# A change to a kernel

A Trainium2 kernel in raw Bass. Each change is traced through the code before it is run; then its result is given, and at the end why.

## The inputs

From the reference program:

~~~python
D_MODEL = 1024
BATCH = 1
SEQ = 512
DEPTH = 1
HEAD_DIM = 64
ATT_SLOTS = 8
DIL_PATTERNS = ((128, 1), (512, 4), (2048, 16))
N_DIL = 3
ATT_SUBHEADS = ATT_SLOTS * N_DIL
ATT_BLOCK = 128
ATT_Q = ATT_SUBHEADS * HEAD_DIM
ATT_KV = ATT_SLOTS * HEAD_DIM
ALIBI_MAX_EXP = 8.0
CONV_CH = 512
CONV_K = 31
MLSTM_HEADS = 4
MLSTM_DH = 128
MLSTM_W = MLSTM_HEADS * MLSTM_DH
MLSTM_CONV_K = 4
MLSTM_CHUNK = 128
N_BRANCH = 3
N_GROUPS_MOE = 4
EXPERTS_PER_GROUP = 8
N_EXPERTS = N_GROUPS_MOE * EXPERTS_PER_GROUP
TOP_K = 2
D_EXPERT = 256
MOE_BLOCK = 128
PLE_DIM = 256
EPS = 1e-6
SPLITS = (ATT_Q, ATT_KV, ATT_KV, 2 * CONV_CH, MLSTM_W, MLSTM_W, MLSTM_W, MLSTM_W,
          MLSTM_HEADS, MLSTM_HEADS, N_BRANCH * D_MODEL)
D_IN = sum(SPLITS)
SPLIT_IDX = tuple(int(c) for c in np.cumsum(SPLITS)[:-1])
kernel_name = "hybrid_dilated_conv_mlstm_hmoe"
~~~

The reference program's inputs, by name, type and shape:

~~~text
x: float32 [1, 512, 1024]
p: float32 [1, 1, 512, 256]
g_mix: float32 [1, 1024]
w_in: float32 [1, 1024, 8712]
conv_w: float32 [1, 31, 512]
conv_b: float32 [1, 512]
conv_ln_g: float32 [1, 512]
conv_ln_b: float32 [1, 512]
mlstm_conv_w: float32 [1, 4, 1024]
mlstm_conv_b: float32 [1, 1024]
mlstm_i_bias: float32 [1, 4]
mlstm_f_bias: float32 [1, 4]
w_br_att: float32 [1, 512, 1024]
w_br_conv: float32 [1, 512, 1024]
w_br_mlstm: float32 [1, 512, 1024]
w_out: float32 [1, 1024, 1024]
g_ffn: float32 [1, 1024]
w_router_g: float32 [1, 1024, 4]
b_router_g: float32 [1, 4]
w_router_e: float32 [1, 1024, 32]
b_router_e: float32 [1, 32]
w_exp_gate: float32 [1, 32, 1024, 256]
w_exp_up: float32 [1, 32, 1024, 256]
w_exp_down: float32 [1, 32, 256, 1024]
g_ple: float32 [1, 1024]
w_ple_gate: float32 [1, 1024, 1024]
w_ple_proj: float32 [1, 256, 1024]
g_final: float32 [1024]
~~~

## The kernel

This version passes the check below. Parts that the changes do not touch are left out, as marked.

~~~python
from contextlib import ExitStack
import numpy as np
import concourse.bass as bass
from concourse import mybir
F32 = mybir.dt.float32
F32R = mybir.dt.float32r
I32 = mybir.dt.int32
ALU = mybir.AluOpType
ACT = mybir.ActivationFunctionType
AXX = mybir.AxisListType.X
P = 128
D = 1024
SEQ = 512
T = SEQ // P
KD = D // P
# ... lines 16 to 45 left out
for _name, _n in (("ident", P), ("upper", P), ("ones", P), ("mean", P), ("causal", P),
# ... lines 47 to 51 left out
NCONST = _at
G_MIX, G_FFN, G_PLE, CONV_W, CONV_B, LN_G, LN_B, MCONV, EPS_COL, IF_BIAS, NCHAN = (
    0, 8, 16, 24, 148, 152, 156, 160, 200, 201, 202)
def constants():
# ... lines 56 to 60 left out
    put("ident", row == col)
# ... lines 62 to 86 left out
def build(nc, x, consts, chan, g_mix, r_bias, g_final, w_cm, w_tm, w_if, w_gate, w_branch, w_out,
          w_router, w_expert, w_pg, w_pp, pT, out):
    expert_rows = nc.dram_tensor("expert_rows", [2 * SEQ, D], F32, kind="Internal").ap()
    x2_rows = nc.dram_tensor("x2_rows", [SEQ, D], F32, kind="Internal").ap()
    bound_rows = nc.dram_tensor("bound_rows", [4 * SEQ], F32, kind="Internal").ap()
    with ExitStack() as ctx:
# ... lines 93 to 96 left out
        def sem(name):
            return ctx.enter_context(nc.semaphore(name))
        x_sb = sb("x_sb", [P, T, D])
        hT = sb("hT", [P, KD, SEQ])
        mT = sb("mT", [P, KD, SEQ])
        cst = sb("cst", [P, NCONST])
# ... lines 103 to 107 left out
        x_parts = parts_in("x_parts", "x_sb", [P, T * D])
# ... lines 109 to 117 left out
        def const(name, rows=P):
            at, n = _C[name]
            return cst[0:rows, at:at + n]
        ident, ones = const("ident"), const("ones")
# ... lines 122 to 165 left out
        xn = Place(4).take(T, D)
        gmix_row = Place(33).take(D)
# ... lines 168 to 180 left out
        ple_rows = [Place(at, memory).take(D) for at, memory in ((16, yflat), (20, yflat), (16, arena), (20, arena))]
        x_flat = x_sb[:, :, :].rearrange("p t d -> p (t d)")
        hT_flat = hT[:, :, :].rearrange("p k s -> p (k s)")
        up_w = [Place(16).take(4096), yflat[:, 0:4096]] + [Place(at).take(4096) for at in (48, 88, 0, 64)] + [hT_flat]
        down_w = [Place(32).take(2048), yflat[:, 4096:6144]] + [Place(at).take(2048) for at in (40, 112, 104)]\
            + [x_flat[:, 0:2 * D], x_flat[:, 2 * D:4 * D]]
# ... lines 187 to 195 left out
        work = cst[:, 5 * P:5 * P + 1792]
        xT = [work[:, b * 512:(b + 1) * 512].rearrange("p (k h s) -> p k h s", k=KD // 2, h=2) for b in range(2)]
        h_high, h_low = mT_parts, hT_parts
        wtm_high = x_parts[:, 0:3 * D].rearrange("p (k c) -> p k c", k=KD)
        w_if_high = x_parts[:, 0:KD * 36].rearrange("p (k c) -> p k c", k=KD)
        w_if_low_parts = Place(16, low_parts).take(KD, 36)
        cm_high = [cm_high_b, x_parts[:, 3 * D:4 * D]]
        gate_high = [x_parts[:, br * D:(br + 1) * D] for br in range(3)]
# ... lines 204 to 208 left out
        wb_high = [x_parts[:, 3 * D:3 * D + 512], x_parts[:, 3 * D + 512:4 * D], Place(30, y_parts).take(4 * P)]
# ... lines 210 to 212 left out
        pple_w = hT_flat[:, 0:2 * D].rearrange("p (k d) -> p k d", k=2)
        p_in = hT_flat[:, 2 * D:2 * D + 2 * SEQ].rearrange("p (k s) -> p k s", k=2)
        junk1, junk3 = bias_flat[:, 0:D], Place(72).take(D)
        junk2 = nc.alloc_sbuf_tensor_at("junk2", [P, 512], mybir.dt.bfloat16, offset=offset_of["cst"] + 4 * (5 * P + 1536))[:, :]
# ... lines 217 to 221 left out
        sg6 = Place(76).take(2, D)
        pl = Place(96)
        yk01, yk23 = pl.take(2, 2, D), Place(56).take(2, 2, D)
        yk = [yk01[:, 0], yk01[:, 1], yk23[:, 0], yk23[:, 1]]
        gfin_sb = Place(84).take(D)
# ... lines 227 to 230 left out
        x2_halves = x2_rows.rearrange("s (h c) -> (s h) c", h=2)
        expert_halves = expert_rows.rearrange("s (h c) -> (s h) c", h=2)
        GU, HT, Y, HIT, HIT_WEIGHT, OVER_HIT = (MM, S_1), S_4, (OUT, S_16), PA, S_16, PB
# ... lines 234 to 271 left out
        nmx = small[:, 38:40]
        den = small[:, 40:48]
        rden = small[:, 48:56]
        ucol = sb("ucol", [P, T, 4])
        ecol = sb("ecol", [P, T, 4])
        square_halves, mean_halves = small[:, 58:62], small[:, 62:66]
        last_mean = (small[:, 56:57], small[:, 57:58], ss4[:, T - 1:T])
        LAST_COLUMNS = (slice(0, 512), slice(512, 768), slice(768, D))
        slope_now = sb("slope_now", [P, 6])
        md = sb("md", [P, 2, T])
        x_loaded = [sem(f"x_loaded{t}") for t in range(T)]
        chan_loaded = sem("chan_loaded")
        ident_loaded = sem("ident_loaded")
        consts_loaded = sem("consts_loaded")
        w_if_then_down_loaded = sem("w_if_then_down_loaded")
        params_loaded = sem("params_loaded")
        cell_set = sem("cell_set")
        x_squared = sem("x_squared")
        rooted = sem("rooted")
        ln_root = sem("ln_root")
        dve_step = sem("dve_step")
# ... lines 293 to 299 stand in the diff
        gates_step = sem("gates_step")
        picked = sem("picked")
        routing_mm = sem("routing_mm")
        x2_spilled = sem("x2_spilled")
        prefix_ready = sem("prefix_ready")
        columns_read = sem("columns_read")
        bound_moved = sem("bound_moved")
        matrix_then_down_loaded = [sem(f"matrix_then_down_loaded{s}") for s in range(4)]
        cm_done = sem("cm_done")
        rounded = sem("rounded")
        h_rounded = sem("h_rounded")
        h_split = sem("h_split")
        cm_split = sem("cm_split")
        tm_split = sem("tm_split")
        gate_split = sem("gate_split")
        branch_rounded = sem("branch_rounded")
        branch_split = sem("branch_split")
        y_rounded = sem("y_rounded")
        y_split = sem("y_split")
        tm_loaded = sem("tm_loaded")
        tm_done = sem("tm_done")
# ... lines 321 to 395 left out
        rows_loaded = [sem(f"rows_loaded{t}") for t in range(T)]
# ... lines 397 to 403 left out
        pg_sig = sem("pg_sig")
        x4_ready = sem("x4_ready")
        x4_squared = sem("x4_squared")
        out_ready = sem("out_ready")
        stored = sem("stored")
        N_PARAMS = 2
        TM_AFTER = 6
        CONV_IN_UNIT = (15, 18, 21, 23, 25, 27, 29, 30, 31)
        CONV_LAST_ROUND = (15, 20, 25, 29, 31, 31, 31, 31, 31)
        OVER_KNOWN = 10
        SCATTERED = NEXP // ROWS * 16
        CM_ORDER = 8
        WO_ROUNDED = ROUNDS * (CM_ORDER + 1) + 3 * KD
        MERGED_ROUNDED, WO_REST_ROUNDED, PG_ROUNDED = (WO_ROUNDED + q * KD for q in (1, 2, 3))
        WO_SPLIT, MERGED_SPLIT, WO_REST_SPLIT, PG_SPLIT = (3 * KD + q * KD for q in range(4))
        MEMORY, ATTENTION = 0, 1
        takes_wait = sb("takes_wait", [1, 4])
        block = ctx.enter_context(nc.Block())
        @block.sync
        def _(sp):
            sp.dma_start(chn[:, :], chan).then_inc(chan_loaded, 16)
# ... lines 425 to 431 stand in the diff
                sp.dma_start(wcm[:, n % 4, :], w_cm[r, n, :, :]).then_inc(matrix_then_down_loaded[n % 4], 16)
            column_weights(0, 0)
            sp.dma_start(w_if_low, w_if.rearrange("p (k c) -> p k c", k=KD)).then_inc(w_if_then_down_loaded, 16)
            for n in range(1, 4):
                column_weights(0, n)
            sp.dma_start(cst[:, P:], consts[:, P:]).then_inc(consts_loaded, 16)
            for dst, src in ((r_b[:, :], r_bias.partition_broadcast(P)), (wr_sb[:, :, :], w_router)):
                sp.dma_start(dst, src).then_inc(params_loaded, 16)
            def token_weights(r):
                sp.wait_ge(if_projected, 1)
                sp.dma_start(wtm, w_tm[r, :, :, :]).then_inc(tm_loaded, 16)
            column_weights(0, 4)
            token_weights(0)
            column_weights(0, 5)
            sp.wait_ge(prefix_ready, 6)
            sp.dma_start(bound_rows.rearrange("(h s) -> h s", h=4), rows[0:4, 2, :]).then_inc(bound_moved, 16)
            column_weights(0, 6)
            sp.wait_ge(bound_moved, 16)
            sp.dma_start(mb.rearrange("p h s -> p (h s)"), bound_rows.partition_broadcast(P)).then_inc(bound_moved, 16)
            column_weights(0, 7)
            for r in range(1, ROUNDS):
# ... lines 453 to 471 left out
            def up_weights_in_halves(n):
                for half in range(2):
                    part = slice(half * 2048, (half + 1) * 2048)
# ... lines 475 to 483 left out
            for t in range(T):
                if t == T - 1:
                    sp.wait_ge(branch_done, 3 * KD - 1)
                sp.dma_start(x_sb[:, t, :], x[t * P:(t + 1) * P, :]).then_inc(x_loaded[t], 16)
            down_weights(RING)
            up_weights(6)
            sp.wait_ge(merged, FREE + KD)
            for n in range(2):
                up_weights(n)
                down_weights(n)
            down_weights(2)
            down_weights(RING + 1)
            sp.wait_ge(x2_mm, T)
            up_weights(2)
            up_weights(3)
            def store_x2(t):
                sp.wait_ge(x2_ready, T + t + 1 + (t == T - 1))
                sp.dma_start(x2_rows[t * P:(t + 1) * P, :], x_sb[:, t, :]).then_inc(x2_spilled, 16)
            for t in range(T - 1):
                store_x2(t)
                if t == 1:
                    sp.wait_ge(x2_spilled, 2 * 16)
                    sp.wait_ge(x2_squared, T + 2)
# ... lines 507 to 518 stand in the diff
            for n in range(RING, NEXP):
                if DOWN_RING <= n < IN_ORDER:
                    sp.wait_ge(down_done, n + 1 - DOWN_RING)
                    down_weights(n)
                sp.wait_ge(up_done, n + 1 - RING)
                up_weights(n)
                if n > IN_ORDER:
                    sp.wait_ge(down_done, n - DOWN_RING)
                    down_weights(n - 1)
            sp.wait_ge(down_done, NEXP - DOWN_RING)
            down_weights(NEXP - 1)
            def x2_row_back(t):
                sp.dma_start(x_sb[:, t, :], x2_rows[t * P:(t + 1) * P, :]).then_inc(rows_loaded[t], 16)
            sp.wait_ge(up_done, 28)
            sp.dma_start(pple_w, w_pp).then_inc(pw_loaded, 16)
            sp.dma_start(p_in, pT).then_inc(pw_loaded, 16)
            sp.dma_start(pg_w[0], w_pg[0, :, :]).then_inc(pg_loaded[0], 16)
            sp.wait_ge(down_done, 29)
            sp.dma_start(pg_w[1], w_pg[1, :, :]).then_inc(pg_loaded[1], 16)
            for t in range(2):
                x2_row_back(t)
            sp.wait_ge(routed, 1)
            n_over = sp.value_load(ctl[0:1, 0:1], min_val=0, max_val=MAX_OVER)
            for b in range(ROWS):
                sp.wait_ge(rows_scattered[b], SCATTERED)
            with sp.If(n_over > 0):
                with sp.Fori(0, MAX_OVER) as j:
                    with sp.If(j < n_over):
                        sp.wait_ge(down_done, NEXP + j)
                        e = sp.value_load(ctl[0:1, bass.ds(j + 1, 1)], min_val=0, max_val=NEXP - 1)
                        sp.dma_start(up_w[3], w_expert[e, :, 0:4096]).then_inc(ov_w, 16)
                        sp.dma_start(down_w[3], w_expert[e, :, 4096:6144]).then_inc(ov_w, 16)
                sp.wait_ge(ov_all, 1)
            for t in range(T):
# ... lines 553 to 559 stand in the diff
                for k in range(2):
                    sp.dma_start(yk[t][:, k, :],
                                 expert_rows[k * SEQ + t * P:k * SEQ + (t + 1) * P, :]).then_inc(rows_loaded[t], 16)
                if t == 1:
                    sp.dma_start(gfin_sb, g_final.partition_broadcast(P)).then_inc(params_loaded, 16)
            for t in range(T - 1):
                sp.wait_ge(out_ready, t + 1)
                sp.dma_start(out[t * P:(t + 1) * P, :], x_sb[:, t, :]).then_inc(stored, 16)
            sp.wait_ge(x4_ready, T)
            sp.dma_start(out[(T - 1) * P:T * P, 0:512], x_sb[:, T - 1, 0:512]).then_inc(stored, 16)
            sp.wait_ge(out_ready, T)
            sp.dma_start(out[(T - 1) * P:T * P, 512:D], x_sb[:, T - 1, 512:D]).then_inc(stored, 16)
            sp.wait_ge(stored, (T + 1) * 16)
        @block.scalar
        def _(act):
            roots = [0]
            def root(dst, total, squared, count):
                roots[0] += 1
                act.wait_ge(squared, count)
                act.activation(dst, total, ACT.Sqrt, scale=1.0 / D, bias=chn[:, EPS_COL:EPS_COL + 1]).then_inc(rooted, 1)
# ... lines 580 to 582 left out
            for t in range(T):
# ... lines 584 to 586 left out
                act.activation(junk1, x_sb[:, t, :], ACT.Square, accum_out=ss[:, t:t + 1]).then_inc(x_squared, 1)
# ... lines 588 to 802 left out
                            round_gate((dt + 1) % 2, b)
                    if br == 0 and dt:
                        round_branch(dt, 2)
                    if br and dt and dt < KD - 1:
                        round_branch(dt + 1, br - 1)
                if dt == 0:
                    for br in range(2):
                        round_branch(1, br)
            for dt in range(KD):
                merged_rounding(dt)
            act.wait_ge(branch_done, 3 * KD)
            wo_rounding(1, 0, KD)
            for i in range(2 * T):
                t, total = i % T, (square_halves, ss2)[i // T]
                act.wait_ge(x2_ready, i + 1 + (i == 2 * T - 1))
                if i:
                    act.wait_ge(x2_squared, i)
                act.activation(junk2, x_sb[:, t, i // T * 512:(i // T + 1) * 512], ACT.Square,
                               accum_out=total[:, t:t + 1]).then_inc(x2_squared, 1)
                if i >= T:
                    act.wait_ge(x2_squared, i + 1)
# ... lines 824 to 829 stand in the diff
            act.activation(per[:, 0, 0, :], per[:, 0, 1, :], ACT.Exp).then_inc(act_step, 1)
            def gate_sigmoid(n, b2):
                act.wait_ge(up_done, n + 1)
                act.activation(sgx[b2], GU[b2][:, 0:P], ACT.Sigmoid, scale=table_w(1, n)).then_inc(gate_sig, 1)
            def hidden_copy(n, b2):
                act.wait_ge(h_turned, n + 1)
                act.activation(hx[b2], HT[:, 0:P].rearrange("p (j s) -> p j s", j=2), ACT.Copy).then_inc(hx_ready, 1)
            def scale_rows(n, b2, slot, scattered):
                act.wait_ge(down_done, n + 1)
                if scattered is not None:
                    act.wait_ge(rows_scattered[slot], scattered)
                act.activation(yr[slot], Y[b2][:, :], ACT.Copy, scale=table_w(0, n)).then_inc(y_scaled, 1)
            act.wait_ge(table_ready, 2)
            def round_pg(k):
                b, part = k // 4, slice(k % 4 * D, (k % 4 + 1) * D)
                if k % 4 == 0:
                    act.wait_ge(pg_loaded[b], 16)
                act.activation(pg_high[b][:, part], pg_w[b][:, part], ACT.Copy,
                               scale=chn[:, G_PLE + k:G_PLE + k + 1]).then_inc(rounded, 1)
            for n in range(NEXP + 1):
                if n:
# ... lines 851 to 881 left out
            for t in range(T):
# ... lines 883 to 887 left out
                act.activation(junk3, x_sb[:, t, :], ACT.Square, accum_out=ss3[:, t:t + 1]).then_inc(x3_squared, 1)
            root(rr3, ss3, x3_squared, T)
            act.wait_ge(tail_rstd, 1)
            for t in range(T - 1):
# ... lines 892 to 903 left out
                act.activation(sg6[:, t % 2], x_sb[:, t, :], ACT.Square, accum_out=ss4[:, t:t + 1]).then_inc(x4_squared, 1)
                root(rr4[:, t:t + 1], ss4[:, t:t + 1], x4_squared, t + 1)
            for piece, cols in enumerate(LAST_COLUMNS):
# ... lines 907 to 909 left out
                act.activation(sg6[:, 1, cols], (S_1, S_4, PA)[piece][:, 0:cols.stop - cols.start],
# ... lines 911 to 916 left out
            act.activation(x_sb[:, T - 1, 0:512], ple_rows[T - 1][:, 0:512], ACT.Copy, scale=rr4[:, T - 1:T]).then_inc(x4_ready, 1)
        @block.tensor
        def _(pe):
            def mm(out, lhsT, rhs, start=True, stop=True):
                return pe.matmul(out, lhsT, rhs, start=start, stop=stop)
            def split_product(out, high, low, rhs_high, rhs_low, first, last_one):
                mm(out, high, rhs_high, first, False)
                mm(out, high, rhs_low, False, False)
                return mm(out, low, rhs_high, False, last_one)
# ... lines 926 to 929 left out
            for t in range(T):
                pe.wait_ge(x_normed, t + 1)
                for half in range(2):
                    for k in range(4):
                        last = pe.transpose(turn_banks[t][half][:, k * P:(k + 1) * P],
                                            xn[:, t, (4 * half + k) * P:(4 * half + k + 1) * P], ident)
                    last.then_inc(x_turned, 1)
            def first_column_tile():
                pe.wait_ge(rounded, 1)
                pe.wait_ge(h_split, 1)
                for k in range(KD):
                    pe.wait_ge(h_rounded, 2 * T - 1 + k // 4)
                    mm(PA[:, :], cm_high[0][:, k * P:(k + 1) * P], h_high[:, k, :], k == 0, False)
                pe.wait_ge(cm_split, 1)
                for k in range(KD):
                    mm(PA[:, :], wcm_low[:, 0, k * P:(k + 1) * P], h_high[:, k, :], False, False)
                for k in range(KD):
                    pe.wait_ge(h_split, 2 * T - 1 + k // 4)
                    last = mm(PA[:, :], cm_high[0][:, k * P:(k + 1) * P], h_low[:, k, :], False, k == KD - 1)
# ... lines 949 to 955 left out
            def turn_columns():
                pe.wait_ge(act_step, 5)
                for q, row in enumerate((1, 4)):
                    for t in range(T):
                        last = pe.transpose(TR[:, (q * T + t) * 4:(q * T + t) * 4 + 4],
                                            rows[0:4, row, t * P:(t + 1) * P], ident[0:4, 0:4])
                last.then_inc(gates_step, 1)
            def column_tile(r, n):
                pe.wait_ge(cm_split, r * CM_ORDER + n + 1)
                pe.wait_ge(bank_read[n % 2], FREE + 6 * r + n // 2)
                for k in range(KD):
                    part = slice(k * P, (k + 1) * P)
# ... lines 968 to 970 left out
            def token_tile(r, u):
# ... lines 972 to 974 left out
                for k in range(KD):
                    part = slice(u * P, (u + 1) * P)
# ... lines 977 to 979 left out
            def scores(r, u):
# ... lines 981 to 984 left out
                for g, bank, keys, k0 in ((1, S_4, kT, 0), (2, S_16, k_swapped, 0), (0, S_1, kT, near)):
                    lo = (1 - s if g == 2 else s) * HEAD
                    n = (i + 1) * P - k0
                    last = mm(bank[:, 0:n], qT[lo:lo + HEAD, g, i * P:(i + 1) * P], keys[lo:lo + HEAD, k0:k0 + n])
                last.then_inc(scores_done, 1)
            def turn(r, u):
# ... lines 991 to 994 left out
                for j in range(u % 4 + 1):
                    last = pe.transpose(TR[:, j * P:(j + 1) * P], psm[:, u % 2, j * P:(j + 1) * P], ident)
                last.then_inc(probs_turned, 1)
            def pv(r, u):
# ... lines 999 to 1002 left out
                for j in range(i + 1):
                    last = mm(OUT[:, i * HEAD:(i + 1) * HEAD], pT_sb[:, u % 2, j * P:(j + 1) * P],
                              tmv[:, j, s * HEAD:(s + 1) * HEAD], j == 0, j == i)
                last.then_inc(pv_done, 1)
            def memory_scores(r, j):
# ... lines 1008 to 1012 left out
                mm(MM[:, 0:(T - j) * P], qk[:, 1, j * P:(j + 1) * P], qk[:, 0, j * P:]).then_inc(m_scores, 1)
            def conv_mean(bank, terms):
                for c in range(ROUNDS):
                    last = mm(bank[:, :], const("mean"), terms[:, c, :], c == 0, c == ROUNDS - 1)
                last.then_inc(ln_mm, 1)
            def merge_gate(dt, br, first=0, end=KD):
# ... lines 1019 to 1022 left out
                for k in range(first, end):
                    part = slice(k * P, (k + 1) * P)
# ... lines 1025 to 1028 left out
            def merge_branch(dt, br):
# ... lines 1030 to 1035 left out
                for k in range(4):
                    part = slice(k * P, (k + 1) * P)
# ... lines 1038 to 1074 left out
            def memory_out(r):
                pe.wait_ge(negmax_ready, r * 8 + 8)
                pe.wait_ge(m_weighted, (r + 1) * T)
                for i in range(T):
                    bank, at = (S_1, S_4)[i // 2], (i % 2) * (DH + 1)
                    for j in range(i + 1):
                        q0 = M_AT[j] + (i - j) * P
                        last = mm(bank[:, at:at + DH + 1], wms[:, q0:q0 + P], tmv[:, j, 2 * P:3 * P + 1], j == 0, j == i)
# ... lines 1083 to 1085 left out
            def memory_turn(r):
                pv(r, 7)
                pe.wait_ge(ym_ready, r + 1)
                for i in range(T):
                    last = pe.transpose(MM[:, i * P:(i + 1) * P], ym[:, i, :], ident)
                last.then_inc(ym_turned, 1)
            def attention_turn(r):
                pe.wait_ge(att_out, FREE + 2 * r + 2)
                for i in range(T):
                    last = pe.transpose(TR[:, i * P:(i + 1) * P], oatt[:, i, :], ident)
# ... lines 1096 to 1132 left out
            def project(i, first=0, end=3 * KD):
                half, tokens = i // T, slice(i % T * P, (i % T + 1) * P)
# ... lines 1135 to 1139 left out
                for n, (part, k) in list(enumerate(last_tile_last if i == 0 else by_part))[first:end]:
# ... lines 1141 to 1148 left out
                    last = mm(bank[:, :], (merged_high, merged_high, merged_low)[part][:, k, tokens],
# ... lines 1150 to 1153 left out
            def turn_rows(t, rows_ready, value, done, read):
                for half in range(2):
# ... lines 1156 to 1158 left out
                    for k in range(4):
                        last = pe.transpose((S_16, OUT)[half][:, k * P:(k + 1) * P],
                                            x_sb[:, t, (4 * half + k) * P:(4 * half + k + 1) * P], ident)
                    last.then_inc(done, 1)
            def turn_half(i):
                t, half = i % T, i // T
                for k in range(4):
# ... lines 1166 to 1170 left out
                    last = pe.transpose((S_16, OUT)[(i + (k // 2 if i == 2 * T - 1 else 0)) % 2][:, at * P:(at + 1) * P],
                                        x_sb[:, t, (4 * half + k) * P:(4 * half + k + 1) * P], ident)
                    if k == 3 or (k == 1 and i == 2 * T - 1):
                        last.then_inc(x2_turned, 1)
            def router(i):
                t, half = i % T, i // T
                for k in range(4):
                    if k % 2 == 0 and (k == 0 or i == 2 * T - 1):
                        pe.wait_ge(h2_ready, i + 1 + k // 2)
                    last = mm(logits_in(t, half), h2_piece[:, k, :], wr_sb[:, 4 * half + k, :],
# ... lines 1181 to 1191 left out
            for i in range(T + 1, 2 * T):
# ... lines 1193 to 1196 left out
                else:
                    project(i, 4, 8)
                    pe.wait_ge(picked, 2)
                    mm(RANKS, const("upper"), tmp[:, 0:2, :], True, False)
                    mm(RANKS[:, NEXP:], ones, tmp[:, 0, :], False, True).then_inc(routing_mm, 1)
# ... lines 1202 to 1204 left out
            def constant_products(count):
                for q in range(count):
                    mm(GU[1][:, 0:P], ident, ident)
# ... lines 1208 to 1211 left out
            def by_slot(bank, at, slots, entries, a, first, end):
                for side in range(2):
                    last = mm(bank[side * BLK:(side + 1) * BLK, at], slots[:, a, :], entries, first, end)
                return last
            for q in range(2):
                mm(LAST_RANKS, ones, tmp[:, q, :].unsqueeze(1).to_broadcast([P, 2, NEXP]), q == 0, False)
            pe.wait_ge(picked, 3)
            mm(LAST_RANKS[:, NEXP:], ones, tmp[:, 2, :], False, False)
            def hits(first, end, starts, stops):
                for k in range(2):
                    for t in range(first, end):
                        a = k * T + t
                        last = by_slot(HIT, slice(0, 2 * NEXP), slot_of, entries_ids[:, a, :, :], a,
# ... lines 1225 to 1230 left out
            mm(LAST_RANKS, const("upper"), tmp[:, 2:T, :], False, True).then_inc(routing_mm, 1)
# ... lines 1232 to 1234 left out
            for q in range(T):
                last = mm(TOTALS, ones, tmp[:, q, :], q == 0, q == T - 1)
            last.then_inc(routing_mm, 1)
            for q in range(5):
                mm(Y[0][:, :], ident, cst[:, 0:512])
            pe.wait_ge(slots_ready, 3)
            for a in range(2 * T):
                last = by_slot(HIT_WEIGHT, slice(0, 2 * NEXP), slot_of, entries_weight[:, a, :, :], a, a == 0, a == 2 * T - 1)
            last.then_inc(routing_mm, 1)
            def over_table():
                pe.wait_ge(slots_ready, 4)
                for a in range(2 * T):
                    last = by_slot(OVER_HIT, slice(0, 4 * OVER), over_slot, over_entries[:, a, :, :], a, a == 0, a == 2 * T - 1)
                last.then_inc(routing_mm, 1)
            def turn_block(n, slot, gathered, value, first=False):
# ... lines 1250 to 1252 left out
                for k in range(KD // 2):
                    last = pe.transpose(TR[:, k * P:(k + 1) * P], xr[slot][:, k * P:(k + 1) * P], ident)
                last.then_inc(rows_turned, 1)
            def up(n, b2, w, gu_free, between=None):
                pe.wait_ge(xT_ready, n + 1)
                gu_free()
                for k in range(KD):
                    if k == KD // 2 and between:
                        between()
                    for side in range(2):
                        last = mm(GU[b2][side * BLK:(side + 1) * BLK, 0:2 * P], xT[b2][:, k % 4, k // 4, :],
                                  w[:, k * 512 + side * 2 * P:k * 512 + (side + 1) * 2 * P], k == 0, k == KD - 1)
                last.then_inc(up_done, 1)
            def turn_hidden(n, b2):
                pe.wait_ge(h_swished, n + 1)
                pe.transpose(HT[:, 0:P], hs[b2], ident).then_inc(h_turned, 1)
            def down(n, b2, w, y_free):
                pe.wait_ge(hx_ready, n + 1)
                y_free()
                for j in range(2):
                    for side in range(2):
                        at = j * 1024 + side * 512
                        last = mm(Y[b2][side * BLK:(side + 1) * BLK, :], hx[b2][:, j, :], w[:, at:at + 512], j == 0, j == 1)
# ... lines 1276 to 1281 stand in the diff
                down(n, n % 2, down_w[n % DOWN_RING], nothing if n < 2 else lambda: pe.wait_ge(y_scaled, n - 1))
            for n in range(NEXP):
                pe.wait_ge(up_loaded[n % RING], (n // RING + 1 + (n % RING in (4, 5))) * 16)
                up(n, n % 2, up_w[n % RING], nothing if n < 2 else lambda: pe.wait_ge(h_swished, n - 1),
                   between=(lambda: turn_hidden(n - 1, (n - 1) % 2)) if n else None)
                if n + 1 < NEXP:
                    slot = (n + 1) % ROWS
                    turn_block(n + 1, slot, rows_gathered[slot], ((n + 1) // ROWS + 1) * 16)
                if n == 3:
                    over_table()
                if n:
                    expert_down(n - 1)
                if n == OVER_KNOWN:
                    pe.wait_ge(routed, 1)
                    n_over = pe.value_load(ctl[0:1, 0:1], min_val=0, max_val=MAX_OVER)
            turn_hidden(NEXP - 1, (NEXP - 1) % 2)
            expert_down(NEXP - 1)
            def ple(t):
                for half in range(2):
                    if t:
                        pe.wait_ge(ple_copied[half], t)
                    for k in range(2):
                        last = mm((PA, PB)[half][:, :], p_in[:, k, t * P:(t + 1) * P],
# ... lines 1305 to 1319 left out
            for t in range(T):
# ... lines 1321 to 1323 left out
                for half in range(2):
# ... lines 1325 to 1329 left out
                    bank, tokens = (PA, PB, S_1, S_4)[n % 4], slice(t * P, (t + 1) * P)
                    if n == 2 * T - 1:
                        break
                    def weights(parts, k):
                        at = (k % 4) * D + half * 512
                        return parts[k // 4][:, at:at + 512]
                    for k in range(KD):
                        mm(bank[:, :], h_high[:, k, tokens], weights(pg_high, k), k == 0, False)
# ... lines 1338 to 1341 left out
                    for k in range(KD):
                        mm(bank[:, :], h_low[:, k, tokens], weights(pg_high, k), False, False)
                    for k in range(KD):
                        if n == 0:
                            pe.wait_ge(gate_split, PG_SPLIT + k + 1)
                        last = mm(bank[:, :], h_high[:, k, tokens], weights(pg_low, k), False, k == KD - 1)
# ... lines 1348 to 1351 left out
            for at, bank in ((0, S_4), (256, PA)):
                by_weights = [(turned, parts, k) for turned, parts in ((h_high, pg_high), (h_low, pg_high), (h_high, pg_low))
                              for k in range(KD)]
                for m, (turned, parts, k) in enumerate(by_weights):
                    column = (k % 4) * D + 512 + at
                    last = mm(bank[:, 0:256], turned[:, k, (T - 1) * P:T * P], parts[k // 4][:, column:column + 256],
# ... lines 1358 to 1360 left out
        def _(dve):
# ... lines 1362 to 1380 left out
            def rstd(root, total, done=None, offset=EPS):
# ... lines 1382 to 1384 left out
                dve.tensor_scalar(total, total, 1.0 / D, offset, ALU.mult, ALU.add).then_inc(dve_step, 1)
                chain(dve.reciprocal(root, root))
                if root.shape[-1] == 1:
                    chain(dve.scalar_tensor_tensor(total, total, root, root, ALU.mult, ALU.mult))
                else:
                    chain(dve.tensor_tensor(total, total, root, ALU.mult))
                    chain(dve.tensor_tensor(total, total, root, ALU.mult))
                chain(dve.tensor_scalar(total, total, -0.5, 1.5, ALU.mult, ALU.add))
                last = dve.tensor_tensor(root, root, total, ALU.mult)
                if done:
                    last.then_inc(done[0], 1)
                    dve.wait_ge(*done)
                else:
                    chain(last)
            def normed_tile(t):
                dve.scalar_tensor_tensor(xn[:, t, :], x_sb[:, t, :], rr[:, t:t + 1], gmix_row, ALU.mult, ALU.mult)\
                   .then_inc(x_normed, 1)
            def h_remainder(t):
                for half in range(2):
                    dve.wait_ge(h_rounded, 2 * t + half + 1)
                    part = (slice(None), slice(4 * half, 4 * half + 4), slice(t * P, (t + 1) * P))
# ... lines 1406 to 1412 stand in the diff
            rstd(rr[:, 2:T], ss[:, 2:T])
            normed_tile(2)
            normed_tile(3)
            def low_part(high, low, weights, rounded_before, done):
                dve.wait_ge(rounded, rounded_before + 1)
                dve.tensor_tensor(low, weights, high.bitcast(F32), ALU.subtract).then_inc(done, 1)
            def cm_tile(r, n):
                low_part(cm_high[n % 2], wcm_low[:, n % 4, :], wcm[:, n % 4, :],
                         r * (CM_ORDER + 1) + n + (n > TM_AFTER), cm_split)
            def gate_tile(h, s, br):
                low_part(gate_high[br], wg_low[s][:, br, :], wg[s][:, br, :],
                         ROUNDS * (CM_ORDER + 1) + 3 * (2 * h + s) + br, gate_split)
            h_remainder(0)
            h_remainder(1)
            cm_tile(0, 0)
            h_remainder(2)
            h_remainder(3)
            dve.wait_ge(w_if_rounded, 1)
            dve.tensor_tensor(w_if_low_parts, w_if_low, w_if_high.bitcast(F32), ALU.subtract).then_inc(w_if_split, 1)
            cm_tile(0, 1)
            cm_tile(0, 2)
# ... lines 1434 to 1669 left out
            def add_x2(i):
# ... lines 1671 to 1675 left out
                for first, end in pieces:
                    part = x_sb[:, t, half * 512 + first:half * 512 + end]
# ... lines 1678 to 1700 left out
            def ranked(first, counts, ready):
                tiles = slice(first, first + 2)
# ... lines 1703 to 1745 left out
            dve.tensor_scalar(mean_halves, square_halves, 1.0 / D, EPS, ALU.mult, ALU.add).then_inc(mean_ready, 1)
# ... lines 1747 to 1848 left out
            def pg_remainder(k):
                b, part = k // 4, slice(k % 4 * D, (k % 4 + 1) * D)
                dve.wait_ge(rounded, PG_ROUNDED + k + 1)
                dve.scalar_tensor_tensor(pg_low[b][:, part], pg_w[b][:, part], chn[:, G_PLE + k:G_PLE + k + 1],
                                         pg_high[b][:, part].bitcast(F32), ALU.mult, ALU.subtract).then_inc(gate_split, 1)
            def ple_second_half(t):
                dve.wait_ge(ple_mm, 2 * t + 2)
                dve.tensor_copy(ple_rows[t][:, 512:D], PB[:, :]).then_inc(ple_copied[1], 1)
            for t in range(3):
                ple_second_half(t)
                if t < 2:
                    pg_remainder(2 * t)
                    pg_remainder(2 * t + 1)
            with dve.If(n_over > 0):
                with dve.Fori(0, MAX_OVER) as j:
                    with dve.If(j < n_over):
                        turned_block(NEXP + j, 0)
                        swiglu(NEXP + j, 0)
            def h3_remainder(t):
                for half in range(2):
                    dve.wait_ge(h_rounded, KD + 2 * t + half + 1)
                    part = (slice(None), slice(4 * half, 4 * half + 4), slice(t * P, (t + 1) * P))
                    dve.tensor_tensor(h_low[part], (S_16, OUT)[half][:, :].rearrange("p (k s) -> p k s", k=4),
                                      h_high[part].bitcast(F32), ALU.subtract).then_inc(h3_split, 1)
            for t in range(T):
# ... lines 1874 to 1880 stand in the diff
                    ple_second_half(3)
                    h3_remainder(0)
                    for k in range(4, KD):
                        pg_remainder(k)
                if t == 1:
                    h3_remainder(1)
            rstd(rr3, ss3, (tail_rstd, 1))
            for t in range(T - 1):
                if t == T - 2:
                    h3_remainder(T - 1)
                for half in range(2):
                    cols = slice(half * 512, (half + 1) * 512)
                    dve.wait_ge(pg_sig, 2 * t + half + 1)
                    if t == 0:
                        dve.wait_ge(ple_copied[half], T)
                    chain(dve.tensor_tensor(ple_rows[t][:, cols], ple_rows[t][:, cols], sg6[:, t % 2, cols], ALU.mult))
                dve.tensor_tensor(x_sb[:, t, :], x_sb[:, t, :], ple_rows[t], ALU.add).then_inc(x4_ready, 1)
                if t == 0:
                    h3_remainder(2)
                rstd(rr4[:, t:t + 1], ss4[:, t:t + 1])
                if t == 0:
                    dve.wait_ge(params_loaded, (N_PARAMS + 1) * 16)
                dve.scalar_tensor_tensor(x_sb[:, t, :], x_sb[:, t, :], rr4[:, t:t + 1], gfin_sb[:, :],
                                         ALU.mult, ALU.mult).then_inc(out_ready, 1)
            t = T - 1
            for piece, cols in enumerate(LAST_COLUMNS):
                dve.wait_ge(pg_sig, 2 * T - 1 + piece)
                chain(dve.tensor_tensor(ple_rows[t][:, cols], ple_rows[t][:, cols], sg6[:, 1, cols], ALU.mult))
                chain(dve.tensor_tensor(x_sb[:, t, cols], x_sb[:, t, cols], ple_rows[t][:, cols], ALU.add))
                dve.tensor_tensor_reduce(out=sg6[:, 0, cols], in0=x_sb[:, t, cols], in1=x_sb[:, t, cols], scale=1.0 / D,
                                         scalar=last_mean[piece - 1] if piece else EPS, op0=ALU.mult, op1=ALU.add,
                                         accum_out=last_mean[piece]).then_inc(x4_squared, 1)
                if piece == 0:
                    chain(dve.tensor_tensor(ple_rows[t][:, cols], x_sb[:, t, cols], gfin_sb[:, cols], ALU.mult))
# ... lines 1915 to 1921 left out
            dve.scalar_tensor_tensor(x_sb[:, t, 512:D], x_sb[:, t, 512:D], rr4[:, t:t + 1], gfin_sb[:, 512:D],
                                     ALU.mult, ALU.mult).then_inc(out_ready, 1)
        @block.gpsimd
        def _(pool):
# ... lines 1926 to 1928 left out
            for r in range(ROUNDS):
                pool.wait_ge(sgo_ready, FREE + r)
                pool.tensor_copy(slope_now[:, :], cst[:, _C["slope"][0] + 6 * r:_C["slope"][0] + 6 * r + 6]).then_inc(slope_ready, 1)
                pool.wait_ge(slope_ready, r + 1)
                pool.tensor_tensor(takes_wait[:, 3:4], ones[0:1, 0:1], ones[0:1, 0:1], ALU.add)
                for s in range(2):
                    for g, (name, at, n) in enumerate((("dist1", 1024, 256), ("dist4", 0, 512), ("dist16", 512, 512))):
                        pool.tensor_scalar(bias[:, s, at:at + n], const(name),
                                           slope_now[:, 3 * s + g:3 * s + g + 1], None,
                                           ALU.mult).then_inc(bias_ready, 1)
                pool.wait_ge(qk_ready, 2 * (r + 1))
                pool.tensor_tensor(mbd.rearrange("p (t s) -> p t s", t=T),
                                   mb[:, r:r + 1, :].rearrange("p a (t s) -> p (a t) s", t=T),
                                   const("causal").unsqueeze(1).to_broadcast([P, T, P]), ALU.add).then_inc(mbd_ready, 1)
                for u in range(8):
                    i = u % 4
                    n, near = (i + 1) * P, min(i + 1, 2) * P
                    dst = psm[:, u % 2, :]
                    pool.wait_ge(exps_done, r * 8 + u + 1)
                    if u >= 2:
                        pool.wait_ge(probs_turned, r * 8 + u - 1)
                    pool.tensor_tensor(dst[:, 0:n], sc[:, u % 2, 0:n], sc[:, u % 2, n:2 * n], ALU.add).then_inc(pool_step, 1)
                    pool.wait_ge(pool_step, r * 8 + u + 1)
# ... lines 1952 to 1958 stand in the diff
                pool.indirect_dma_start(out=xr[slot], out_offset=None, in_=x2_halves,
                                        in_offset=bass.IndirectOffsetOnAxis(ap=token_halves, axis=0),
                                        bounds_check=2 * SEQ - 1, oob_is_err=False).then_inc(done, 16)
            def scatter_rows(slot, row_halves, done):
                pool.indirect_dma_start(out=expert_halves,
                                        out_offset=bass.IndirectOffsetOnAxis(ap=row_halves, axis=0),
                                        in_=yr[slot], in_offset=None, bounds_check=4 * SEQ - 1,
                                        oob_is_err=False).then_inc(done, 16)
            for n in range(ROWS):
                gather_rows(n, table[:, 0, n:n + 1], rows_gathered[n])
            for n in range(NEXP):
                slot = n % ROWS
                if n + ROWS < NEXP:
                    pool.wait_ge(rows_turned, n + 1)
                    gather_rows(slot, table[:, 0, n + ROWS:n + ROWS + 1], rows_gathered[slot])
                pool.wait_ge(y_scaled, n + 1)
                scatter_rows(slot, table[:, 1, n:n + 1], rows_scattered[slot])
                if n == OVER_KNOWN:
                    pool.wait_ge(routed, 1)
                    n_over = pool.value_load(ctl[0:1, 0:1], min_val=0, max_val=MAX_OVER)
# ... lines 1979 to 1996 left out
def layout(a):
# ... lines 1998 to 2002 left out
    cols = lambda at, n=P: w[:, :, at:at + n]
    swapped = lambda at: np.concatenate([cols(at + HEAD, HEAD), cols(at, HEAD)], -1)
    cm = [[(swapped if at == Q0 + 1024 else cols)(at + r * P)
           for at in (MQ0, MK0, CONV0 + CH, CONV0, Q0, Q0 + 512, Q0 + 1024, K0)] for r in range(ROUNDS)]
    w_if = np.zeros((P, KD, 36), np.float32)
    w_if[:, :, 0:4], w_if[:, :, 32:36] = cols(IF0, 4), cols(IF0 + 4, 4)
    tm = [np.concatenate([cols(V0 + r * P), cols(MO0 + r * P), cols(MV0 + r * P)], -1) for r in range(ROUNDS)]
    order = ((2, "w_br_mlstm"), (0, "w_br_att"), (1, "w_br_conv"))
    gate = [[cols(GATE0 + b * D + dt * P) for b, _ in order] for dt in range(KD)]
# ... lines 2012 to 2014 left out
    chan = [per(f("g_mix")), per(f("g_ffn")), per(f("g_ple"))]
    chan += [f("conv_w")[:, r * P:(r + 1) * P].T for r in range(ROUNDS)]
    chan += [per(f("conv_b")), per(f("conv_ln_g")), per(f("conv_ln_b"))]
    for r in range(ROUNDS):
        q, k = slice(r * P, (r + 1) * P), slice(CH + r * P, CH + (r + 1) * P)
# ... lines 2020 to 2026 left out
    experts = np.concatenate([
        gate_up.transpose(0, 2, 1, 4, 3, 5).reshape(NEXP, P, -1),
        f("w_exp_down").reshape(NEXP, 2, P, D).transpose(0, 2, 1, 3).reshape(NEXP, P, -1)], -1)
    return {k: c(v) for k, v in {
# ... lines 2031 to 2033 left out
        "g_mix": f("g_mix"),
# ... lines 2035 to 2048 left out
def kernel(**inputs):
# ... lines 2050 to 2058 left out
    args.append(nc.dram_tensor("out_0", (SEQ, D), F32, kind="ExternalOutput").ap())
    build(nc, *args)
    r = _run(nc, [{f"in_{n}": v for n, v in arrays.items()}], core_ids=[0])
    return r.results[0]["out_0"].reshape(1, SEQ, D)
~~~

## The check

Each version is built for the chip and then run in the instruction-level simulator with its race detector on. The run must end, and the outputs must be finite and agree with the reference within bounds. A version can fail by a data race, a semaphore race, a deadlock, NaN or inf, wrong values, a read of memory that it has not written, or a refusal by the build. The simulator fills memory that was never written with NaN and refuses most reads of bytes that still belong to an earlier tile. The race detector takes semaphore waits and drains, with what follows from them, as order. Queue order serves between TensorE's matmuls and transposes, except in the row-tile case below; on another engine it does not order a compute instruction's write after an earlier compute instruction's read, whatever the distance. It also counts as data races, when nothing orders them, two engines on one PSUM bank and 32-partition quadrant, reads included; two matmuls from different row tiles of one tiling mode into one bank and quadrant; and two Pool instructions in which different Q7 cores both read or both write the same 16 partitions, the cores being counted from each operand's start partition. A wait on an engine's compute instruction covers its earlier compute instructions. Most reads of SBUF or PSUM bytes last written under another tensor's name are refused, padding included.

## Change 1, to the kernel above

~~~diff
--- before.py
+++ after.py
@@ -293,7 +293,7 @@
         act_step = sem("act_step")
         x_normed = sem("x_normed")
         x_turned = sem("x_turned")
-        gmix_then_rows_loaded = sem("gmix_then_rows_loaded")
+        gmix_then_rows_moved = sem("gmix_then_rows_moved")
         w_if_rounded = sem("w_if_rounded")
         w_if_split = sem("w_if_split")
         if_projected = sem("if_projected")
@@ -425,7 +425,7 @@
             for t in range(T):
                 sp.dma_start(x_sb[:, t, :], x[t * P:(t + 1) * P, :]).then_inc(x_loaded[t], 16)
                 if t == 0:
-                    sp.dma_start(gmix_row, g_mix.partition_broadcast(P)).then_inc(gmix_then_rows_loaded, 16)
+                    sp.dma_start(gmix_row, g_mix.partition_broadcast(P)).then_inc(gmix_then_rows_moved, 16)
                     sp.dma_start(cst[:, 0:P], consts[:, 0:P]).then_inc(ident_loaded, 16)
             def column_weights(r, n):
                 sp.wait_ge(cm_done, r * CM_ORDER + n + 1)
@@ -507,12 +507,12 @@
                     sp.wait_ge(x2_turned, T + 2)
                     down_weights(5)
             sp.wait_ge(x2_mm, 2 * T)
-            store_x2(T - 1)
             down_weights(3)
             down_weights(4)
             up_weights_in_halves(4)
             up_weights_in_halves(5)
-            sp.wait_ge(x2_spilled, T * 16)
+            sp.wait_ge(x2_spilled, (T - 1) * 16)
+            sp.wait_ge(gmix_then_rows_moved, 32)
             sp.wait_ge(x2_squared, 2 * T)
             sp.wait_ge(x2_turned, 2 * T + 1)
             down_weights(6)
@@ -553,7 +553,7 @@
                 if t >= 2:
                     x2_row_back(t)
                 if t == 0:
-                    for cols, loaded in ((slice(0, 512), rows_loaded[0]), (slice(512, D), gmix_then_rows_loaded)):
+                    for cols, loaded in ((slice(0, 512), rows_loaded[0]), (slice(512, D), gmix_then_rows_moved)):
                         for k in range(2):
                             sp.dma_start(yk[0][:, k, cols], expert_rows[k * SEQ:k * SEQ + P, cols]).then_inc(loaded, 16)
                     continue
@@ -824,6 +824,7 @@
                     act.wait_ge(mean_ready, 1)
                     act.activation(rr2[:, t:t + 1], ss2[:, t:t + 1], ACT.Sqrt, scale=1.0 / D,
                                    bias=mean_halves[:, t:t + 1]).then_inc(rooted, 1)
+            act.dma_start(x2_rows[(T - 1) * P:T * P, :], x_sb[:, T - 1, :]).then_inc(gmix_then_rows_moved, 16)
             act.wait_ge(picked, T)
             act.activation(t4[:, :, :], t4[:, :, :], ACT.Exp).then_inc(act_step, 1)
             act.wait_ge(picked, T + 2)
@@ -1276,6 +1277,8 @@
                 last.then_inc(down_done, 1)
             def nothing():
                 pass
+            for q in range(3):
+                mm(Y[0][:, :], ident, cst[:, 0:512])
             turn_block(0, 0, rows_gathered[0], 16, first=True)
             def expert_down(n):
                 pe.wait_ge(down_loaded[n % DOWN_RING], down_count(n))
@@ -1406,7 +1409,7 @@
                     dve.tensor_tensor(h_low[part], turn_banks[t][half][:, :].rearrange("p (k s) -> p k s", k=4),
                                       h_high[part].bitcast(F32), ALU.subtract).then_inc(h_split, 1)
             rstd(rr[:, 0:1], ss[:, 0:1])
-            dve.wait_ge(gmix_then_rows_loaded, 16)
+            dve.wait_ge(gmix_then_rows_moved, 16)
             normed_tile(0)
             rstd(rr[:, 1:2], ss[:, 1:2])
             normed_tile(1)
@@ -1874,7 +1877,7 @@
                 dve.wait_ge(rows_loaded[t], 48)
                 for cols in (slice(0, D),) if t else (slice(0, 512), slice(512, D)):
                     if cols.start:
-                        dve.wait_ge(gmix_then_rows_loaded, 48)
+                        dve.wait_ge(gmix_then_rows_moved, 64)
                     chain(dve.tensor_tensor(x_sb[:, t, cols], x_sb[:, t, cols], yk[t][:, 0, cols], ALU.add))
                     dve.tensor_tensor(x_sb[:, t, cols], x_sb[:, t, cols], yk[t][:, 1, cols], ALU.add).then_inc(x3_ready, 1)
                 if t == 0:
@@ -1952,7 +1955,8 @@
                     pool.tensor_tensor(dst[:, n - near:n], dst[:, n - near:n], sc[:, u % 2, 2 * n:2 * n + near],
                                        ALU.add).then_inc(probs_ready, 1)
             pool.wait_ge(table_ready, 1)
-            pool.wait_ge(x2_spilled, T * 16)
+            pool.wait_ge(x2_spilled, (T - 1) * 16)
+            pool.wait_ge(gmix_then_rows_moved, 32)
             def take_wait(cell):
                 pool.tensor_tensor(takes_wait[:, cell:cell + 1], ones[0:1, 0:1], ones[0:1, 0:1], ALU.add)
             def gather_rows(slot, token_halves, done):
~~~

### Trace

1. The diff, hunk by hunk.
 - Semaphore `gmix_then_rows_loaded` becomes `gmix_then_rows_moved`.
 - SP's `gmix_row` load increments the new name.
 - SP loses `store_x2(T - 1)`. The `x2_spilled` wait falls from 64 to 48, and a wait of 32 on the renamed semaphore is added.
 - The `yk[0]` second-half loads use the new name.
 - ACT gains a DMA from `x_sb[:, 3, :]` to `x2_rows[384:512]` with +16.
 - PE gains three matmuls into `Y[0]` before `turn_block(0, ...)`.
 - DVE's early wait of 16 is renamed, and its late wait goes from 48 to 64.
 - Pool's `x2_spilled` wait falls from 64 to 48, plus the wait of 32.

2. Total of the renamed semaphore. Increments are 16 (gmix), 16 (ACT store) and 2 x 16 (the `k` loop over `slice(512, D)`). The final value is 64. DVE's late wait is 64, so it needs every increment. The old total was 16 + 32 = 48, so the new constant follows the new store.

3. Can a different increment meet the early wait of 16? ACT's store comes after ACT passes `x2_ready` 9, and those increments come from DVE's `add_x2`, later on the DVE queue than `dve.wait_ge(gmix_then_rows_moved, 16)`. Only the gmix load can meet the 16. It is also fully landed before ACT starts its DMA, so its partial engine increments do not mix with the store's. The skill's DMA page warns about two DMAs in flight on one semaphore; these two are never in flight together.

4. Can SP's row loads meet the waits of 32? SP issues them after its own wait of 32, so SP's wait closes. Pool's wait stands before its gathers and scatters. SP reaches the loads only after `sp.wait_ge(rows_scattered[b], SCATTERED)`, which Pool's later scatters increment. Both waits of 32 therefore mean gmix plus the ACT store.

5. Semaphore `x2_spilled`. The loop `for t in range(T - 1): store_x2(t)` gives three increments, 48 in all. The wait of `2 * 16` sits at t = 1, before tile 2's store is issued. The waits of 48 then need all three. No printed line still waits for 64.

6. Is tile 3 complete when ACT stores it? The removed `store_x2(3)` waited for `x2_ready` at T + 3 + 1 + 1 = 9. ACT's loop at i = 7 executes `act.wait_ge(x2_ready, i + 1 + (i == 2 * T - 1))`, which is 9. At i = 3 it waited for 4, the first half of tile 3. The DMA is placed after the loop on the same sequencer, so it is issued after both halves and both pieces of the last half. ACT may issue HWDGE DMAs, source and destination are both [128, 1024] fp32, and no cast occurs. ACT's squares only read `x_sb`, so two reads raise nothing.

7. Who overwrites tile 3 of `x_sb` next? `down_w[6]` is `x_flat[:, 2 * D:4 * D]`, tiles 2 and 3. SP issues `down_weights(6)` after `x2_spilled` 48 (tile 2's store), 32 on the renamed semaphore (tile 3's store), `x2_squared` 8 and `x2_turned` 9. All readers of the two tiles are covered. `down_weights(5)` writes tiles 0 and 1 and keeps its own guards.

8. Who reads `x2_rows[384:512]`? Pool's gathers come after both of Pool's waits, and both rest on DMA completion. `x2_row_back(3)` is on SP after SP's wait of 32. DRAM order holds on both paths.

9. The removed block also took away SP's `x2_ready` 9 ahead of `down_weights(3)`, `down_weights(4)` and the two `up_weights_in_halves`. Did that wait guard their targets?
 The targets are `Place(112)`, `Place(104)`, `Place(0)` and `Place(64)`, all arena space. None is in `x_sb`, so the final adds into tile 3 do not overlap them.
 The preceding `sp.wait_ge(x2_mm, 2 * T)` stands for the last projection, which reads the merged parts and the output weights. PE's own waits on the rounding and splitting of those operands bring ACT's and DVE's earlier work along.
 What remains is DVE work up to `x2_ready` 9, `add_x2(7)` among it, which works on a bank and `x_sb`. Its lines 1671 to 1675 are left out, as are 475 to 483 inside the halves function. From printed lines no arena access is left exposed.

10. Can this form a cycle? ACT's DMA waits for nothing new and follows waits that ACT already had. SP no longer waits for DVE before the four weight loads, which loosens it. SP's wait of 32 depends on ACT finishing the square loop, and `x2_squared` 8 already required that. Pool's wait of 32 has the same source, before any scatter is needed. ACT's loop needs nothing from `down_weights(6)` or from the gathers. No cycle appears.

11. The new PE matmuls. `Y[0]` is `OUT`, one bank. `ident` is [128, 128] and `cst[:, 0:512]` is [128, 512], so the output is 512 fp32, exactly one bank, in fp32, with start and stop set. The columns are the first four 128-wide constants; `work` begins at `5 * P` and `junk2` lies beyond it, so neither `xT` nor `junk2` overwrites the operand. The same operands feed the five earlier matmuls, after constants have already been used by PE, so the load is covered.

12. Does another engine touch `OUT` at that time? Its earlier readers are those of the turned x2 halves. The last router product needs the `h2_ready` copies from that bank, and PE waited for them before that router product and the routing products after it. The later tables are in PA, S_16 and PB: `HIT`, `HIT_WEIGHT` and `OVER_HIT`. DVE may be reading `HIT_WEIGHT` in S_16 while these matmuls run, but that is another bank. `RANKS`, `TOTALS` and `LAST_RANKS` are defined in lines left out. Their products are issued before the five matmuls into `OUT`, and PE then passes `slots_ready` 3, which comes later in the routing work.

13. Does the dummy result leak? The first reader of `OUT` afterwards is `scale_rows(0, 0, ...)`, after `down_done` 1. `down(0, 0, ...)` writes both column halves of the bank with `j == 0` as start, so the old values are overwritten in PE order. ACT reads nothing from `Y[0]` before that. PE to PE order serves, since all are full-row products.

14. The tail. For t = 0 the first half needs `rows_loaded[0]` 48: the row back plus two loads. The second half needs 64, hence both second-half `yk` loads. The full increments are required, so no partly landed data is consumed.

15. Weighing. Semaphore counts, the DMA source and destination orders and the new matmuls close on printed lines. The riskiest new access is ACT's DMA read of `x_sb[:, 3, :]` against `down_weights(6)`, closed by `sp.wait_ge(gmix_then_rows_moved, 32)`, with Pool's gathers closed by the same value. The remaining doubt is an unseen arena access once guarded by the removed `x2_ready` 9. The forecast is a pass.

Verdict before the run: it passes the check (chance of passing: 84 in 100).

### Result

The version passed the check.

## Why change 1 passed

A near version failed with a semaphore race:

~~~text
SemaphoreRace: Activation (I-1140) increments semaphore 124:x2_spilled from 48 to 64 and is not ordered after SP (I-207)'s wait for it >= 32, which can be met by SP (I-202) (incremented it to 16), SP (I-204) (incremented it to 32) and also by SP (I-204) (incremented it to 32) and this update: on hardware the wait may pass after either.
~~~

From that version to this one (the hunks that bear on the fault; 4 others are left out):

~~~diff
--- before.py
+++ after.py
@@ -512,5 +512,6 @@
             up_weights_in_halves(4)
             up_weights_in_halves(5)
-            sp.wait_ge(x2_spilled, T * 16)
+            sp.wait_ge(x2_spilled, (T - 1) * 16)
+            sp.wait_ge(gmix_then_rows_moved, 32)
             sp.wait_ge(x2_squared, 2 * T)
             sp.wait_ge(x2_turned, 2 * T + 1)
@@ -824,5 +825,5 @@
                     act.activation(rr2[:, t:t + 1], ss2[:, t:t + 1], ACT.Sqrt, scale=1.0 / D,
                                    bias=mean_halves[:, t:t + 1]).then_inc(rooted, 1)
-            act.dma_start(x2_rows[(T - 1) * P:T * P, :], x_sb[:, T - 1, :]).then_inc(x2_spilled, 16)
+            act.dma_start(x2_rows[(T - 1) * P:T * P, :], x_sb[:, T - 1, :]).then_inc(gmix_then_rows_moved, 16)
             act.wait_ge(picked, T)
             act.activation(t4[:, :, :], t4[:, :, :], ACT.Exp).then_inc(act_step, 1)
@@ -1877,5 +1878,5 @@
                 for cols in (slice(0, D),) if t else (slice(0, 512), slice(512, D)):
                     if cols.start:
-                        dve.wait_ge(gmix_then_rows_loaded, 48)
+                        dve.wait_ge(gmix_then_rows_moved, 64)
                     chain(dve.tensor_tensor(x_sb[:, t, cols], x_sb[:, t, cols], yk[t][:, 0, cols], ALU.add))
                     dve.tensor_tensor(x_sb[:, t, cols], x_sb[:, t, cols], yk[t][:, 1, cols], ALU.add).then_inc(x3_ready, 1)
@@ -1955,5 +1956,6 @@
                                        ALU.add).then_inc(probs_ready, 1)
             pool.wait_ge(table_ready, 1)
-            pool.wait_ge(x2_spilled, T * 16)
+            pool.wait_ge(x2_spilled, (T - 1) * 16)
+            pool.wait_ge(gmix_then_rows_moved, 32)
             def take_wait(cell):
                 pool.tensor_tensor(takes_wait[:, cell:cell + 1], ones[0:1, 0:1], ones[0:1, 0:1], ALU.add)
~~~

The delicate place is the store of tile 3, the last of four, moved from SP to ACT while SP still runs `sp.wait_ge(x2_spilled, 2 * 16)`. SP issues only the stores of tiles 0 and 1 before that wait. ACT's store waits for `x2_ready` and `x2_squared`, and no printed line makes it wait for SP to pass that 32, or for both stores that the 32 counts to complete.

The near version gave ACT's store `.then_inc(x2_spilled, 16)`. The message names this: SP's wait for >= 32 can be met by both SP stores, or by I-204 together with ACT's I-1140. The rule is the message's; the DMA page supports it, since two DMAs in flight on one semaphore can fill each other's count.

Here the line is `.then_inc(gmix_then_rows_moved, 16)`. `x2_spilled` keeps only SP's three increments, the third issued after the wait for 32, so 48 means all three. On the reused semaphore the stages are apart: DVE waits for 16 before the work behind `x2_ready`; SP and Pool wait for 32; the two loads of `yk[0]`'s second half come after SP's wait and after `rows_scattered`, whose scatters follow Pool's wait. DVE's last wait takes the whole 64.

The trace in hindsight. The forecast was right. Steps 3, 4 and 5 decided it: they put each increment in its own stage. Step 5 counts the SP stores correctly but never asks whether ACT's store could have met the 32, which is the near version's fault.

Step 13 is false where it says `down` "writes both column halves of the bank". `Y[b2][side * BLK:(side + 1) * BLK, :]` is two partition ranges, each over all columns; the conclusion stands.

Steps 3 and 9 rest on left-out lines: where `x2_ready` is incremented, what `Place` maps to, and the body of `up_weights_in_halves`. The pass settles step 9's doubt about the removed wait for `x2_ready` 9 for the simulator only; no chip run is shown.

To carry over. When a DMA moves to another issuing engine, check every remaining wait on its old semaphore, intermediate values included, for whether the moved increment could meet it early. On a reused semaphore, check that each increment is ordered after each earlier wait, or after the increments that the wait counted.
